# A change to a kernel

A Trainium2 kernel in raw Bass. Each change is traced through the code before it is run; then its result is given, and at the end why.

## The inputs

From the reference program:

~~~python
D_MODEL = 1024
BATCH = 1
SEQ = 512
DEPTH = 2
DEC_BATCH = 8
DEC_SEQ = 1
PAST_LEN = 2048
PAGE_SIZE = 128
EPS = 1e-5
ROPE_THETA = 10000.0
A_HEADS = 8
A_HEAD_DIM = 64
A_WIDTH = A_HEADS * A_HEAD_DIM
A_BRANCHES = ((128, 1), (512, 4), (2048, 16))
A_BUF = 2048
A_QBLOCK = 128
B_HEADS = 4
B_KEY_DIM = 64
B_VAL_DIM = 128
B_QK_WIDTH = B_HEADS * B_KEY_DIM
B_V_WIDTH = B_HEADS * B_VAL_DIM
B_GATE_RANK = 16
B_GATE_TAU = 16.0
B_CHUNK = 64
L0_SPLITS = (A_WIDTH, A_WIDTH, A_WIDTH, B_QK_WIDTH, B_QK_WIDTH, B_V_WIDTH, B_GATE_RANK, B_V_WIDTH)
L0_IN = A_WIDTH * 3 + B_QK_WIDTH * 2 + B_V_WIDTH * 2 + B_GATE_RANK
L0_MIX = A_WIDTH + B_V_WIDTH
C_INNER = 2 * D_MODEL
C_HEAD_DIM = 64
C_HEADS = C_INNER // C_HEAD_DIM
C_GROUPS = 8
C_STATE = 128
C_CONV = 4
C_CONV_DIM = C_INNER + 2 * C_GROUPS * C_STATE
C_CHUNK = 128
L1_IN = C_INNER + C_CONV_DIM + C_HEADS
DT_MIN = 1e-3
DT_MAX = 1e-1
D_FF = 4 * D_MODEL
kernel_name = 'dilated_gla_ssd_hybrid_step'
~~~

The reference program's inputs, by name, type and shape:

~~~text
x_prompt: float32 [1, 512, 1024]
x_sample: float32 [8, 1, 1024]
cache_win_k: float32 [1, 8, 2048, 8, 64]
cache_win_v: float32 [1, 8, 2048, 8, 64]
state_gla: float32 [1, 8, 4, 64, 128]
state_conv: float32 [1, 8, 3, 4096]
state_ssm: float32 [1, 8, 32, 64, 128]
norm_mix: float32 [2, 1024]
norm_mlp: float32 [2, 1024]
norm_final: float32 [1024]
w_in_ab: float32 [1, 1024, 3088]
w_gate_b: float32 [1, 16, 256]
b_gate_b: float32 [1, 256]
w_onorm_b: float32 [1, 128]
w_out_ab: float32 [1, 1024, 1024]
w_in_c: float32 [1, 1024, 6176]
conv_w: float32 [1, 4, 4096]
conv_b: float32 [1, 4096]
dt_bias: float32 [1, 32]
a_log: float32 [1, 32]
d_skip: float32 [1, 32]
w_gnorm_c: float32 [1, 2048]
w_out_c: float32 [1, 2048, 1024]
w_up: float32 [2, 1024, 4096]
w_down: float32 [2, 4096, 1024]
~~~

## The kernel

This version passes the check below. Parts that the changes do not touch are left out, as marked.

~~~python
from contextlib import ExitStack
import numpy as np
import concourse.bass as bass
from concourse import mybir
F32 = mybir.dt.float32
U32 = mybir.dt.uint32
ALU = mybir.AluOpType
ACT = mybir.ActivationFunctionType
AX = mybir.AxisListType.X
P = 128
D = 1024
DC = D // P
TP = 512
NB = 8
T = TP + NB
LO, HI = 256, T - 256
NT = TP // P
EPS = 1e-5
AH, AD = 8, 64
AW = AH * AD
HP = AW // P
WIN = 2048
BRANCHES = ((128, 1), (512, 4), (2048, 16))
NBR = len(BRANCHES)
BH, BK, BV = 4, 64, 128
GP = BH // 2
RANK, TAU, CH = 16, 16.0, 64
NCH = TP // CH
FF = 4096
FC = FF // P
CI = 2048
CG, CHD, CN = 8, 64, 128
CJ = 4
CH_ALL = CG * CJ
# ... lines 35 to 38 left out
PT_AT = [sum(TP - k * P for k in range(kt)) for kt in range(NT)]
PT_COPIES = ((4, PT_AT[0], PT_AT[1]), (5, PT_AT[1], PT_AT[2]), (6, PT_AT[2], PT_AT[3] + P))
RING = 8
SLOTS = 2
SSD_UNITS = 6
# ... lines 44 to 48 left out
U_SSD = U_DOWN0 + DC * (FF // D)
# ... lines 50 to 55 left out
T_GATE = T_ATT + 3 * HP
T_GLA = T_GATE + 1
# ... lines 58 to 63 left out
T_DT = T_NORM2 + 1
# ... lines 65 to 76 left out
class Tally:
# ... lines 78 to 85 left out
    def done(self, ins, sem):
        self.mark(ins, sem)
        if self.round is None:
            self.eng.wait_ge(sem, self.total[id(sem)])
        else:
            n = self.here[id(sem)]
            per = self.per.get(self.name)
            self.eng.wait_ge(sem, n if per is None else self.round * per[id(sem)] + n)
# ... lines 94 to 97 left out
def build(nc, A):
    ctx = ExitStack()
    with ctx:
        sems = {}
        def sem(name):
            if name not in sems:
                sems[name] = ctx.enter_context(nc.semaphore(name))
            return sems[name]
        def sb(name, shape, dt=F32, stack=ctx):
            return stack.enter_context(nc.sbuf_tensor(name, shape, dt))
        def flat(ap):
            names = "abcd"[:len(ap.shape) - 1]
            return ap.rearrange(f"p {' '.join(names)} -> p ({' '.join(names)})")
        B = [ctx.enter_context(nc.psum_tensor(f"bank{i}", [P, 512], F32)) for i in range(8)]
        ring = sb("ring", [P, RING, DC, P])
        h = sb("h", [P, DC, T])
        hn = sb("hn", [P, DC, T])
# ... lines 115 to 122 left out
        wdt = sb("wdt", [P, DC, CH_ALL])
# ... lines 124 to 141 left out
        wonorm = sb("wonorm", [P, 1], stack=a)
        mixT = sb("mixT", [P, DC, T], stack=a)
        samp = sb("samp", [NB, 3, AW], stack=a)
        gath = sb("gath", [P, SLOTS, NBR, AW], stack=a)
        gprod = sb("gprod", [P, NBR, AW], stack=a)
# ... lines 147 to 158 left out
        rg = sb("rg", [P, BH, T], stack=a)
# ... lines 160 to 167 left out
        probs = sb("probs", [P, NT, TP], stack=b0)
        pstat = sb("pstat", [P, 4, NT], stack=b0)
        pt = sb("pt", [P, sum(TP - kt * P for kt in range(NT))], stack=b0)
# ... lines 171 to 181 stand in the diff
        sdec = sb("sdec", [P, GP, NB], stack=b1)
        rows_left = flat(gath[:])
        gst = rows_left[:, 0:(NCH + 1) * P].rearrange("p (c v) -> p c v", v=P)
        ketok = rows_left[:, (NCH + 1) * P:(NCH + 1) * P + TP].rearrange("p (t k) -> p t k", k=P)
        gvtok = rows_left[:, (NCH + 1) * P + TP:(NCH + 1) * P + 3 * TP].rearrange("p (e t v) -> p e t v", e=2, v=P)
        gsamp = sb("gsamp", [NB, 3, P], stack=b1)
        att = sb("att", [P, 2, NT, P], stack=b1)
# ... lines 189 to 239 left out
        copied = [sem("pair0_copied"), sem("pair1_copied")]
        ring_in = [sem(f"ring{s}_in") for s in range(RING)]
# ... lines 242 to 252 left out
        def turns_before(n):
            return n // 2
# ... lines 255 to 264 left out
        def _(sp):
            for i in range(DC // 2):
                sp.dma_start(h[:, 2 * i:2 * i + 2], A["xT"][:, 2 * i:2 * i + 2]).then_inc(x_in[i], 16)
            def load(w, s):
                sp.dma_start(flat(ring[:, s]), A["units"][w]).then_inc(ring_in[s], 16)
# ... lines 270 to 276 left out
            with sp.Fori(1, U_SSD // RING) as i:
                for s in range(RING):
                    sp.wait_ge(units_multiplied, i * RING + (s + 1 - RING))
# ... lines 280 to 300 left out
        def _(pool):
# ... lines 302 to 328 left out
            pool.wait_ge(sem("samp_ready"), HP)
# ... lines 330 to 333 left out
            for gp in range(GP):
# ... lines 335 to 337 left out
                else:
                    pool.wait_ge(sem("o_copied"), AH)
                    pool.wait_ge(sem("v_written"), 16 * HP)
                    pool.wait_ge(sem("k_written"), 16 * HP)
# ... lines 342 to 345 left out
                pool.dma_start(A["pgla"][gp], gst[:, NCH]).then_inc(sem("gla_prompt_out"), 16)
            for n in range(2 * NB - 4):
                cache_copy(U_UP0 + 5 * n)
            pool.wait_ge(units_multiplied, U_SSD)
            def states(g):
                pool.dma_start(flat(ss0[:]), A["ssm0"][g]).then_inc(sem("ssm_in"), 16)
# ... lines 352 to 354 left out
                nc.gpsimd.tensor_tensor(sxdiag, flat(sxdt[:]).unsqueeze(1).to_broadcast((NB, NB, GW)),
                                        deltac[:].unsqueeze(2).to_broadcast((NB, NB, GW)), ALU.mult).then_inc(
# ... lines 357 to 359 left out
                for half in (slice(0, NB // 2), slice(NB // 2, NB)):
                    s = ss0[:, half].rearrange("p b j q -> p (b j) q")
                    decays = sadec[:, half].rearrange("p b j -> p (b j)").unsqueeze(2)
                    nc.gpsimd.tensor_tensor(s, s, decays.to_broadcast((P, NB // 2 * CJ, CHD)), ALU.mult).then_inc(
                        sem("ssm_decayed"), 1)
                pool.wait_ge(sem("ssm_read"), g + 1)
                pool.dma_start(A["ssm1"][g], flat(ss0[:])).then_inc(sem("ssm_out"), 16)
                pool.wait_ge(sem("states_kept"), g + 1)
                pool.dma_start(A["pssm"][g], flat(pssm[:])).then_inc(sem("pssm_out"), 16)
# ... lines 369 to 372 left out
            pool.dma_start(A["pconv"], flat(pconv[:])).then_inc(sem("layer1_out"), 16)
            pool.dma_start(A["sconv"], flat(sconv[:])).then_inc(sem("layer1_out"), 16)
# ... lines 375 to 378 left out
            pool.wait_ge(sem("gla_prompt_out"), 16 * GP)
            pool.wait_ge(sem("gla_state_out"), 16 * GP)
        @block.tensor
        def _(pe):
            mm = nc.tensor.matmul
            def unit(w, n, s, count, src, first=0, last=True, start=True, ready=None, blocks=range(DC), used=True,
                     between=None):
                pe.wait_ge(ring_in[s], count * 16)
                for cols, half in MATMULS:
                    for k in blocks:
                        if ready is not None:
                            pe.wait_ge(*ready(k, cols.start > 0))
                        x = mm(half(n), ring[:, s, k], src[:, first + k, cols],
                               start=start and k == blocks[0], stop=last and k == blocks[-1])
                        if between is not None and not (cols.start and k == blocks[-1]):
                            between(k + DC * (cols.start > 0))
                x.then_inc(units_multiplied if used else sem("parts_multiplied"), 1)
            def bank_free(n, more=0):
                if n >= 2:
                    pe.wait_ge(copied[n % 2], turns_before(n) + more)
            def norm(r, n):
                bank_free(n)
                pe.wait_ge(squares_added, (r + 1) * DC)
                for cols, half in MATMULS:
                    mm(half(n), ones, rstd[:, cols], start=True, stop=True).then_inc(norm_summed, 1)
            def normed(r):
                return lambda k, high: (hn_ready, 2 * DC * r + DC * high + k + 1)
# ... lines 406 to 408 left out
            def project():
# ... lines 410 to 417 left out
                unit(w, n, w % RING, w // RING + 1, hn,
                     ready=normed(0) if w == 0 else None)
            def gates():
                n = T_GATE
                bank_free(n)
                pe.wait_ge(late_consts_in, 16 * len(LATE_CONSTS))
                for cols, half in MATMULS:
                    for k in range(DC):
                        x = mm(half(n)[0:RANK], wglow[:, k], hn[:, k, cols], start=k == 0, stop=k == DC - 1)
                x.then_inc(sem("glow_summed"), 1)
            def rotate(hp):
# ... lines 429 to 436 stand in the diff
                    x.then_inc(sem("rotated"), 1)
            def to_tokens(hp):
                pe.wait_ge(sem("rope_done"), 2 * hp + 2)
                n = T_ATT + 3 * hp + 2
                pe.wait_ge(copied[n % 2], turns_before(n) + 1)
# ... lines 442 to 446 left out
            def scores(hp, e):
                hd = 2 * hp + e
                if e == 1:
                    pe.wait_ge(sem("pt_copied"), hd * len(PT_COPIES))
                rows = slice(AD * e, AD * e + AD)
                for i, j in enumerate(ORDERS[e]):
                    if e == 0 and i == 2:
                        pe.wait_ge(sem("samp_ready"), hp + 1)
                    if e == 1 and i == 3:
                        pe.wait_ge(sem("o_copied"), hd)
                    mm(B[4 + j][:, 0:(j + 1) * P], qr[rows, j * P:(j + 1) * P], kr[rows, 0:(j + 1) * P],
                       start=True, stop=True).then_inc(sem("scored"), 1)
            def mix_values(hp, e):
                hd = 2 * hp + e
                pe.wait_ge(sem("p_ready"), (hd + 1) * NT)
# ... lines 462 to 468 left out
                for kt in range(NT):
                    pe.wait_ge(sem("pt_copied"), hd * len(PT_COPIES) + min(kt, 2) + 1)
                    mm(B[7][AD * e:AD * e + AD, kt * P:TP], vtok[:, kt, AD * e:AD * e + AD],
                       pt[:, PT_AT[kt]:PT_AT[kt] + TP - kt * P], start=kt == 0, stop=kt == NT - 1,
# ... lines 473 to 479 stand in the diff
                    pe.wait_ge(sem("keys_scored"), b - 1)
                mm(B[4 + b % 2][:, 0:AW], selb[:, b, :], samp[:, 0, :], start=True, stop=True).then_inc(
                    sem("sample_q_spread"), 1)
            def sample_rows():
                pe.wait_ge(sem("keys_scored"), NB)
                for i in range(NBR):
                    pe.transpose(B[6][0:NB * AH, i * P:(i + 1) * P], s3[:, i, :], ident[:])
# ... lines 487 to 512 left out
            def gate_logits(gp):
                if gp == 0:
                    pe.wait_ge(copied[T_GATE % 2], turns_before(T_GATE) + 1)
                    pe.wait_ge(sem("pt_copied"), AH * len(PT_COPIES))
                    pe.wait_ge(sem("o_copied"), AH)
                else:
                    pe.wait_ge(sem("gate_folded"), gp)
                for j, cols in enumerate((slice(0, LO), slice(LO, T))):
                    x = mm(B[6 + j][:, 0:cols.stop - cols.start], wgate[:, gp * P:(gp + 1) * P], glow[:, cols],
# ... lines 522 to 527 stand in the diff
                x.then_inc(sem("loga_turned"), 1)
            def gate_sums(gp):
                pe.wait_ge(sem("latok_ready"), gp + 1)
                if gp:
                    pe.wait_ge(sem("sums_copied"), gp)
                for t in range(NT):
                    x = mm(B[7][:, t * P:(t + 1) * P], latok[:, t, :], tri64[:], start=True, stop=True)
                x.then_inc(sem("gates_summed"), 1)
            def gla_tokens(gp):
                if gp == 0:
                    pe.wait_ge(sem("sample_out"), 2)
                else:
                    pe.wait_ge(sem("gla_std"), 2 * gp)
                pe.wait_ge(sem("k_end_ready"), gp + 1)
                for i in range(2):
                    n = T_GLA + 6 * gp + 2 + i
                    pe.wait_ge(copied[n % 2], turns_before(n) + 1)
                for t in range(NT):
                    pe.transpose(B[6][:, t * P:(t + 1) * P], flat(ee[:, gp])[:, t * P:(t + 1) * P], ident[:])
                    pe.transpose(B[7][:, t * P:(t + 1) * P], vg[:, 2 * gp, t * P:(t + 1) * P], ident[:])
                    pe.transpose(B[4][:, t * P:(t + 1) * P], vg[:, 2 * gp + 1, t * P:(t + 1) * P], ident[:])
                for i, src in enumerate((kg[:, gp], vg[:, 2 * gp], vg[:, 2 * gp + 1])):
                    x = pe.transpose(B[5][0:NB, i * P:(i + 1) * P], src[:, TP:T], ident[:])
                x.then_inc(sem("gla_turned"), 1)
# ... lines 552 to 612 left out
                project()
                mix_values(hp, 1)
            for b in range(NB):
# ... lines 616 to 625 stand in the diff
            project()
# ... lines 627 to 633 stand in the diff
            def out_half(j, part):
                n, w = (T_OUT0, T_OUT0B)[part] + j, U_OUT0 + j
                bank_free(n)
                unit(w, n, w % RING, w // RING + 1, mixT, blocks=range(part * HP, (part + 1) * HP), used=part == 1,
                     ready=(lambda k, high: (sem("gla_mixed"), k - HP + 1)) if part == 1 and j == 0 else None)
            gla_tokens(0)
# ... lines 640 to 660 left out
            def mlp(layer, r, t_norm, t_up, t_down, u_up, u_down, load_up):
                norm(r, t_norm)
                def up(i):
                    for s in range(RING):
                        bank_free(t_up + s, i * (RING // 2))
                        unit(i * RING + (u_up + s), t_up + s, s, i + (load_up[s] + 1), hn,
                             ready=normed(r) if isinstance(i, int) and s == 0 else None)
# ... lines 668 to 670 left out
                with pe.Fori(0, DC // 2) as i:
                    for s in range(RING):
                        part = s % (FF // D)
                        n = t_down + s // (FF // D)
                        if part == 0:
                            bank_free(n, i)
                        pe.wait_ge(hidden, layer * FC + (part + 1) * DC)
                        unit(None, n, s, i + (load_up[s] + FC // RING + 1), hid, first=part * DC,
# ... lines 679 to 698 stand in the diff
                    pe.transpose(B[6][:, t * P:(t + 1) * P], conv[:, d, 2, t * P:(t + 1) * P], ident[:])
                for i in range(3):
                    pe.transpose(B[7][0:NB, 32 + i * P:32 + (i + 1) * P], conv[:, d, i, TP:T], ident[:])
                mm(B[7][:, 0:16], tri[:], flat(dag[:, d, 0:NT]), start=True, stop=True)
                mm(B[7][:, 16:32], ones, flat(dag[:, d, 0:NT]), start=True, stop=True)
                mm(B[7][:, 416:448], ones[0:NB], flat(sadg[:, d]), start=True, stop=True).then_inc(
# ... lines 705 to 781 left out
            def ssd_mix(g, d, project, products=2 * DC):
# ... lines 783 to 794 left out
                ssd_intra(g)
                project(4)
# ... lines 797 to 803 stand in the diff
                ssd_mix(i * 2 + 1, 1, lambda j, between=None: ssd_project(i * 2 + 2, j, between))
                ssd_mix(i * 2 + 2, 0, lambda j, between=None: ssd_project(i * 2 + 3, j, between))
            def out_ahead(j, part, between=None):
                n, w = T_OUT1 + j, 2 * j + part
                if part == 0:
                    bank_free(n)
                else:
                    pe.wait_ge(sem("yout_ready"), CG - 1)
                pe.wait_ge(ring_in[w], 16 * (U_SSD // RING + (CG if w < SSD_UNITS else 0) + 1))
# ... lines 813 to 851 left out
        def _(act):
            run = nc.scalar.activation
            tally = Tally(act)
            step = sem("act_step")
            for name in NORM_CONSTS:
                act.dma_start(const_tiles[name][:], A["consts"][name]).then_inc(norm_consts_in, 16)
            def norm(r, n, t_written):
                for k in range(DC):
                    if r == 0:
                        act.wait_ge(x_in[k // 2], 16)
                    else:
                        act.wait_ge(copied[(t_written + k) % 2], turns_before(t_written + k) + 1)
                    run(hn[:, k], h[:, k], ACT.Square).then_inc(squares, 1)
# ... lines 865 to 868 left out
                run(std[:, 0:LO], lo(n), ACT.Sqrt, bias=eps[:, 0:1], scale=1.0 / D).then_inc(std_ready, 1)
                act.wait_ge(norm_summed, 2 * r + 2)
                run(std[:, LO:T], hi(n), ACT.Sqrt, bias=eps[:, 0:1], scale=1.0 / D).then_inc(copied[n % 2], 1)
            def copy_turn(n, dst, units=None, scale=1.0):
                if units is not None:
                    act.wait_ge(units_multiplied, units)
                run(dst[:, 0:LO], lo(n), ACT.Copy, scale=scale).then_inc(step, 1)
                run(dst[:, LO:T], hi(n), ACT.Copy, scale=scale).then_inc(copied[n % 2], 1)
# ... lines 877 to 879 left out
            def copy_next():
                w = at[0]
                if w >= U_OUT0:
                    return
                at[0] += 1
                if w < U_GLA:
                    n, hp, i = T_ATT + w, w // 3, w % 3
                    if hp:
                        if i < 2:
                            act.wait_ge(sem("rotated"), 2 * hp)
                            act.wait_ge(sem("rope_done"), 2 * hp)
                        else:
                            act.wait_ge(sem("v_turned"), hp)
                            act.wait_ge(sem("v_written"), 16 * hp)
                    copy_turn(n, (qraw, kraw, vraw)[i], w + 1, SCALE if i == 0 else 1.0)
                    return
                n, gp, i = T_GLA + w - U_GLA, (w - U_GLA) // 6, (w - U_GLA) % 6
                if w == U_GLA:
                    act.wait_ge(sem("glow_summed"), 1)
                    run(glow[:, 0:LO], lo(T_GATE)[0:RANK], ACT.Copy).then_inc(step, 1)
                    tally.total[id(step)] += 1
                    run(glow[:, LO:T], hi(T_GATE)[0:RANK], ACT.Copy).then_inc(copied[T_GATE % 2], 1)
                if i < 4:
                    copy_turn(n, (qg[:, gp], kg[:, gp], vg[:, 2 * gp], vg[:, 2 * gp + 1])[i], w + 1,
                              BK ** -0.5 if i == 0 else 1.0)
                else:
                    act.wait_ge(units_multiplied, w + 1)
                    run(rg[:, 2 * gp + i - 4, 0:LO], lo(n), ACT.Tanh, scale=0.5).then_inc(step, 1)
                    tally.total[id(step)] += 1
                    run(rg[:, 2 * gp + i - 4, LO:T], hi(n), ACT.Tanh, scale=0.5).then_inc(sem("r_tanh"), 1)
            def exps(hd):
                for i, j in enumerate(ORDERS[hd % 2]):
                    act.wait_ge(sem("masked"), hd * NT + i + 1)
                    run(probs[:, j, 0:(j + 1) * P], probs[:, j, 0:(j + 1) * P], ACT.Exp, bias=pstat[:, 1, j:j + 1],
                        accum_out=pstat[:, 2, j:j + 1]).then_inc(sem("expd"), 1)
            def pt_copies(hd):
                if hd:
                    act.wait_ge(sem("pv_done"), hd * NT)
                for i, (bank, at, end) in enumerate(PT_COPIES):
                    act.wait_ge(sem("p_turned"), hd * len(PT_COPIES) + i + 1)
                    run(pt[:, at:end], B[bank][:, 0:end - at], ACT.Copy).then_inc(sem("pt_copied"), 1)
            for _ in range(3):
                copy_next()
            for hp in range(HP):
# ... lines 924 to 928 left out
                copy_next()
                pt_copies(2 * hp + 1)
            def gate_exp(gp):
                act.wait_ge(sem("gate_folded"), gp + 1)
# ... lines 933 to 960 stand in the diff
            def gla(gp):
                act.wait_ge(sem("gla_turned"), gp + 1)
                tally.done(run(flat(ketok), B[6][:], ACT.Copy), step)
                run(flat(gvtok[:, 0]), B[7][:], ACT.Copy).then_inc(sem("gla_tok_act"), 1)
                copy_next()
                copy_next()
                act.wait_ge(sem("gla_sample_kv"), gp + 1)
                for e in range(2):
                    run(gt[:, 4 + e, 0:TP], B[6 + e][:], ACT.Copy).then_inc(sem("gla_o_copied"), 1)
                copy_next()
                act.wait_ge(sem("gla_sample_out"), gp + 1)
                for e in range(2):
                    tally.done(run(gt[:, 4 + e, TP:T], B[4 + e][:, 0:NB], ACT.Copy), step)
                act.wait_ge(sem("gla_o_copied"), 2 * gp + 2)
                for e in range(2):
                    run(gt[:, 2 + e, :], gt[:, 4 + e, :], ACT.Square).then_inc(sem("gla_squares"), 1)
                copy_next()
                act.wait_ge(sem("gla_squares_summed"), gp + 1)
                for e in range(2):
                    tally.done(run(gt[:, 2 + e, 0:LO], B[4 + 2 * e][:, 0:LO], ACT.Sqrt, bias=eps[:, 0:1],
                                   scale=1.0 / BV), step)
                    run(gt[:, 2 + e, LO:T], B[5 + 2 * e][:, 0:HI], ACT.Sqrt, bias=eps[:, 0:1],
                        scale=1.0 / BV).then_inc(sem("gla_std"), 1)
            for gp in range(GP):
                gla(gp)
            def mlp_up(t_up, u_up, p=0):
                with act.Fori(0, FC // RING) as i:
                    for s in range(RING):
                        act.wait_ge(units_multiplied, i * RING + (u_up + s + 1))
                        run(hid[:, i * RING + s, 0:LO], lo(t_up + s), ACT.Relu).then_inc(sem("relu_low"), 1)
                        run(hid[:, i * RING + s, LO:T], hi(t_up + s), ACT.Relu).then_inc(
                            copied[(t_up + s) % 2], 1)
            norm(1, T_NORM1, T_OUT0B)
            act.wait_ge(sem("gla_prompt_out"), 16 * GP)
            act.wait_ge(sem("gla_state_out"), 16 * GP)
# ... lines 996 to 1000 left out
            run(flat(dts[:, 2]), flat(dts[:, 1]), ACT.Exp).then_inc(sem("dt_expd"), 1)
            ct = Tally(act)
            cstep, mstep = sem("act_conv_step"), sem("act_ssd_step")
            def conv_in(g, j):
                n = T_SSD + j
                act.wait_ge(units_multiplied, g * SSD_UNITS + (U_SSD + j + 1))
# ... lines 1007 to 1010 left out
                run(xe[:, j, 3:3 + LO], lo(n), ACT.Copy).then_inc(cstep, 1)
                run(xe[:, j, 3 + LO:3 + TP], hi(n)[:, 0:LO], ACT.Copy).then_inc(cstep, 1)
                run(xs[:, j, 3, :], hi(n)[:, LO:HI], ACT.Copy).then_inc(copied[n % 2], 1)
# ... lines 1014 to 1021 left out
            def gate(g, d, i):
                n = T_SSD + 4 + i
                act.wait_ge(units_multiplied, g * SSD_UNITS + (U_SSD + 4 + i + 1))
                run(gz[:, d, i, 0:LO], lo(n), ACT.Tanh, scale=0.5).then_inc(cstep, 1)
                run(gz[:, d, i, LO:T], hi(n), ACT.Tanh, scale=0.5).then_inc(sem("z_tanh"), 1)
            def mix(g, d, nxt):
# ... lines 1028 to 1033 left out
                run(flat(sadec[:]), B[7][:, 416:448], ACT.Exp).then_inc(sem("sadec_ready"), 1)
                run(flat(btok[:]), B[6][:], ACT.Copy).then_inc(sem("btok_ready"), 1)
                act.wait_ge(sem("cum_left"), g + 1)
                run(flat(dec[:]), flat(cum[:, 1]), ACT.Exp).then_inc(mstep, 1)
                run(flat(toend[:]), flat(toend[:]), ACT.Exp).then_inc(sem("decay_exps"), 1)
# ... lines 1039 to 1043 left out
                for i, j in enumerate((2, 3, 0, 1)):
                    act.wait_ge(sem("decays_read"), g * 4 + (i + 1))
                    rows = slice(CHD * (j % 2), CHD * (j % 2) + CHD)
                    run(efeat[rows, j // 2, :], B[4 + j][rows, P:TP], ACT.Exp).then_inc(sem("decays_featured"), 1)
                    run(flat(seg[:, j]), flat(seg[:, j]), ACT.Exp).then_inc(sem("seg_expd"), 1)
# ... lines 1049 to 1085 left out
        def _(dve):
            V = nc.vector
            tally = Tally(dve)
            step = sem("vec_step")
# ... lines 1090 to 1095 left out
            def norm(r, n):
# ... lines 1097 to 1100 left out
                for cols, _ in MATMULS:
                    if cols.start == 0:
                        dve.wait_ge(std_ready, r + 1)
                    else:
                        dve.wait_ge(copied[n % 2], turns_before(n) + 1)
# ... lines 1106 to 1123 left out
            def next_gate():
                w = at[0]
                if w >= U_OUT0:
                    return
                at[0] += 1
                i = (w - U_GLA) % 6
                if w < U_GLA or i < 4:
                    return
                n, tile = T_GLA + w - U_GLA, (w - U_GLA) // 6 * 2 + i - 4
                dve.wait_ge(sem("r_tanh"), tile + 1)
                V.scalar_tensor_tensor(rg[:, tile, 0:LO], rg[:, tile, 0:LO], 1.0, lo(n), ALU.add,
                                       ALU.mult).then_inc(sem("r_gated"), 1)
                V.scalar_tensor_tensor(rg[:, tile, LO:T], rg[:, tile, LO:T], 1.0, hi(n), ALU.add,
                                       ALU.mult).then_inc(copied[n % 2], 1)
            def rope(hp):
                if hp:
                    dve.wait_ge(sem("k_written"), 16 * hp)
                for i, (raw, out) in enumerate(((qraw, qr), (kraw, kr))):
                    dve.wait_ge(sem("rotated"), 2 * hp + i + 1)
                    V.tensor_tensor(rt[:, 0, 0:LO], B[4 + 2 * i][:, 0:LO], sin[:, 0:LO], ALU.mult).then_inc(
                        sem("rope_part"), 1)
                    V.tensor_tensor(rt[:, 0, LO:T], B[5 + 2 * i][:, 0:HI], sin[:, LO:T], ALU.mult).then_inc(
# ... lines 1146 to 1155 left out
            def mask(hd):
                if hd:
                    dve.wait_ge(sem("p_turned"), hd * len(PT_COPIES))
                for i, j in enumerate(ORDERS[hd % 2]):
                    w = (j + 1) * P
                    dve.wait_ge(sem("scored"), hd * NT + i + 1)
# ... lines 1162 to 1164 left out
            def normalise(hd):
                for i, j in enumerate(ORDERS[hd % 2]):
                    dve.wait_ge(sem("expd"), hd * NT + i + 1)
# ... lines 1168 to 1173 left out
                do(V.tensor_copy(mixT[rows, hp, 0:TP], B[7][rows, :]), "o_copied")
# ... lines 1175 to 1192 left out
                do(V.scalar_tensor_tensor(e, x, -1.0, x, ALU.mult, ALU.min), "gate_folded")
            def log_gate(gp):
                x, e, s, s2, p, t = (gt[:, i] for i in range(6))
                dve.wait_ge(sem("gate_expd"), gp + 1)
                log1p_tail(e, s, s2, p, t)
                do(V.tensor_scalar(x, x, 0.0, 1.0 / TAU, ALU.min, ALU.mult))
                do(V.scalar_tensor_tensor(loga[:, gp], p, -2.0 / TAU, x, ALU.mult, ALU.add), "loga_ready")
            def gate_decays(gp):
# ... lines 1201 to 1208 stand in the diff
                dve.wait_ge(sem("sample_q_spread"), b + 1)
                dve.wait_ge(sem(f"gathered{b % SLOTS}"), 16 * NBR * (b // SLOTS + 1))
                do(V.tensor_tensor(gprod[:], gath[:, b % SLOTS], B[4 + b % 2][:].unsqueeze(1).to_broadcast((P, NBR, AW)),
                                   ALU.mult))
                do(V.tensor_reduce(s3[:, :, b * AH:(b + 1) * AH],
                                   gprod[:].rearrange("p i (k d) -> p i k d", k=AH), AX, ALU.add), "keys_scored")
                if b == 1:
                    dve.wait_ge(sem("v_written"), 16 * HP)
# ... lines 1217 to 1232 stand in the diff
            do(V.tensor_copy(vrep, B[7][0:NB * AH, :]))
            do(V.tensor_tensor_reduce(kscr, B[4][0:NB * AH, :], krep, 1.0, 0.0, ALU.mult, ALU.add,
                                      sst[:, 1:2]))
            do(V.tensor_reduce(sst[:, 0:1], B[6][0:NB * AH, 0:NBR * P], AX, ALU.max))
            do(V.tensor_tensor(sst[:, 0:1], sst[:, 0:1], sst[:, 1:2], ALU.max))
            do(V.tensor_scalar(sst[:, 2:3], sst[:, 0:1], -1.0, None, ALU.mult), "sample_max")
            next_gate()
            dve.wait_ge(sem("sample_expd"), 1)
            do(V.scalar_tensor_tensor(sst[:, 5:6], sst[:, 4:5], float(NBR), sst[:, 3:4], ALU.mult, ALU.add))
            do(V.reciprocal(sst[:, 6:7], sst[:, 5:6]))
            do(V.scalar_tensor_tensor(sst[:, 7:8], sst[:, 4:5], float(NBR), sst[:, 6:7], ALU.mult, ALU.mult))
            do(V.tensor_scalar(sdiag[:], ident[0:NB * AH, 0:NB * AH], sst[:, 7:8], None, ALU.mult))
# ... lines 1245 to 1250 stand in the diff
            mixed = B[5][:, 0:HP * NB * 2].rearrange("p (a b e) -> p a b e", a=HP, b=NB)
            for e in range(2):
                rows = slice(AD * e, AD * e + AD)
                do(V.tensor_copy(mixT[rows, 0:HP, TP:T], mixed[rows, :, :, e]), "sample_out")
            def scaled(gp):
                for i in range(2):
                    n = T_GLA + 6 * gp + i
                    dve.wait_ge(copied[n % 2], turns_before(n) + 1)
                if gp:
                    dve.wait_ge(sem("gla_out"), gp)
                dve.wait_ge(sem("decays_ready"), gp + 1)
# ... lines 1262 to 1270 stand in the diff
                dve.wait_ge(sem("gla_tok_act"), gp + 1)
                for e2 in range(2):
# ... lines 1273 to 1279 stand in the diff
                       "gla_masked" if e2 else None)
                dve.wait_ge(sem("gla_added"), gp + 1)
                for ch in range(NCH):
                    add = B[4 + ch % 2][:, (ch // 2) * P:(ch // 2 + 1) * P]
                    last = "gla_chained" if ch == NCH - 1 else None
                    if ch == 0:
                        do(V.tensor_copy(gst[:, 1], add))
# ... lines 1287 to 1312 stand in the diff
                    sem("h_low"), 1)
                V.tensor_tensor(h[:, block_of_h, LO:T], h[:, block_of_h, LO:T], hi(n), ALU.add).then_inc(
                    copied[n % 2], 1)
            def mlp(r, t_norm, t_up, t_down, u_down, up_turns):
                norm(r, t_norm)
                with dve.Fori(0, FC // RING) as i:
                    for s in range(RING):
                        dve.wait_ge(copied[(t_up + s) % 2], i * (RING // 2) + (turns_before(t_up + s) + 1))
# ... lines 1321 to 1323 left out
                with dve.Fori(0, DC // 2) as i:
                    for s in range(2):
                        residual(t_down + s, i * 2 + s, i * RING + (u_down + (s + 1) * (FF // D)))
                        add_square(r + 1, i * 2 + s)
            def halves(*blocks):
# ... lines 1329 to 1342 stand in the diff
                add_square(1, j)
            mlp(1, T_NORM1, T_UP0, T_DOWN0, U_DOWN0, FC)
            norm(2, T_NORM2)
            dve.wait_ge(sem("dt_summed"), 1)
            bank = B[2 * (T_DT % 2)]
# ... lines 1348 to 1351 left out
            ins = V.tensor_tensor(dts[0:NB, 0, NT], bank[0:NB, NT * CH_ALL:(NT + 1) * CH_ALL], dtb[0:NB], ALU.add)
            ins.then_inc(copied[T_DT % 2], 1)
            dve.wait_ge(copied[T_DT % 2], turns_before(T_DT) + 1)
# ... lines 1355 to 1365 left out
            def cdo(ins, name=None):
                conv_tally.done(ins, cstep if name is None else sem(name))
            def mdo(ins, name=None):
                mix_tally.done(ins, mstep if name is None else sem(name))
# ... lines 1370 to 1378 left out
            def taps(g, d, j):
                n = T_SSD + j
                dve.wait_ge(copied[n % 2], g * (SSD_UNITS // 2) + (turns_before(n) + 1))
# ... lines 1382 to 1405 left out
            def gate(g, d, i):
                n = T_SSD + 4 + i
                dve.wait_ge(sem("z_tanh"), g * 2 + (i + 1))
                V.scalar_tensor_tensor(gz[:, d, i, 0:LO], gz[:, d, i, 0:LO], 1.0, lo(n), ALU.add,
                                       ALU.mult).then_inc(sem("z_low"), 1)
                V.scalar_tensor_tensor(gz[:, d, i, LO:T], gz[:, d, i, LO:T], 1.0, hi(n), ALU.add,
                                       ALU.mult).then_inc(copied[n % 2], 1)
            def normed(g, d):
                dve.wait_ge(sem("y_std"), g + 1)
                norm_tally.start("normed", g)
                norm_tally.done(V.reciprocal(yrstd[:], ystd[:]), nstep)
                for i in range(2):
                    norm_tally.done(V.scalar_tensor_tensor(yout[:, g * 2 + i], yT[:, i], pg[:, d, 22 + i:23 + i],
                                                           yrstd[:], ALU.mult, ALU.mult),
                                    sem("yout_ready") if i else nstep)
                norm_tally.end()
            norm_tally, nstep = Tally(dve), sem("vec_norm_step")
            norm_tally.per["normed"] = {id(nstep): 2, id(sem("yout_ready")): 1}
# ... lines 1424 to 1427 left out
            def mix(g, d, nxt, prev):
# ... lines 1429 to 1497 left out
                for t in range(NT):
# ... lines 1499 to 1502 left out
                    mdo(V.tensor_tensor(std1[:], st[:, t - 1], dec[:, t].unsqueeze(2).to_broadcast((P, CJ, CHD)),
                                        ALU.mult))
                    mdo(V.tensor_tensor(st[:, t] if t < NT - 1 else pssm[:], std1[:], add, ALU.add),
                        "states_kept" if t == NT - 1 else None)
# ... lines 1507 to 1513 stand in the diff
                    mdo(V.tensor_tensor(yT[:, i, 0:TP], yT[:, i, 0:TP], B[6 + i][:], ALU.add),
                        "y_read" if i else None)
# ... lines 1516 to 1522 left out
                n = T_SSD + 5
                dve.wait_ge(copied[n % 2], g * (SSD_UNITS // 2) + (turns_before(n) + 1))
# ... lines 1525 to 1530 stand in the diff
                    gate(nxt, 1 - d, 1)
                mix_tally.end()
# ... lines 1533 to 1595 left out
    for gp in range(GP):
# ... lines 1597 to 1672 left out
~~~

## The check

Each version is built for the chip and then run in the instruction-level simulator with its race detector on. The run must end, and the outputs must be finite and agree with the reference within bounds. A version can fail by a data race, a semaphore race, a deadlock, NaN or inf, wrong values, a read of memory that it has not written, or a refusal by the build. The simulator fills memory that was never written with NaN and refuses most reads of bytes that still belong to an earlier tile.

## Change 1, to the kernel above

~~~diff
--- before.py
+++ after.py
@@ -171,11 +171,10 @@
         b0.close()
         b1 = ExitStack()
         gt = sb("gt", [P, 6, T], stack=b1)
-        vdiag = gt[0:NB, 2:6].rearrange("p i t -> p (i t)")[:, 0:2 * NB * P].rearrange(
-            "p (e b v) -> p e b v", e=2, b=NB)
+        vdiag = sb("vdiag", [NB, 2, NB, P], stack=b1)
         loga = sb("loga", [P, GP, T], stack=b1)
-        latok = sb("latok", [P, NT, P], stack=b1)
-        bT = sb("bT", [P, NCH, CH], stack=b1)
+        latok = gprod[:, 0].rearrange("p (t k) -> p t k", k=P)
+        bT = gprod[:, 1].rearrange("p (c t) -> p c t", c=NCH)
         eb = sb("eb", [P, GP, NCH, CH], stack=b1)
         enb = sb("enb", [P, GP, NCH, CH], stack=b1)
         ee = sb("ee", [P, GP, NCH, CH], stack=b1)
@@ -429,8 +428,9 @@
                 for i, (raw, n) in enumerate(((qraw, T_ATT + 3 * hp), (kraw, T_ATT + 3 * hp + 1))):
                     pe.wait_ge(copied[n % 2], turns_before(n) + 1)
                     if hp and not i:
+                        pe.wait_ge(sem("pt_copied"), 2 * hp * len(PT_COPIES))
+                    elif hp:
                         pe.wait_ge(sem("o_copied"), 2 * hp)
-                        pe.wait_ge(sem("pt_copied"), 2 * hp * len(PT_COPIES))
                     for j, cols in enumerate((slice(0, LO), slice(LO, T))):
                         x = mm(B[4 + 2 * i + j][:, 0:cols.stop - cols.start], rotm[:], raw[:, cols],
                                start=True, stop=True)
@@ -473,7 +473,6 @@
                        skip_group_check=True).then_inc(sem("pv_done"), 1)
             def sample_q(b):
                 if b < 2:
-                    pe.wait_ge(sem("o_copied"), AH)
                     pe.wait_ge(sem("pt_copied"), AH * len(PT_COPIES))
                     pe.wait_ge(sem("samp_ready"), HP)
                 else:
@@ -522,6 +521,7 @@
                            start=True, stop=True)
                 x.then_inc(sem("gate_logits"), 1)
             def gate_turn(gp):
+                pe.wait_ge(sem("gate_folded"), GP)
                 pe.wait_ge(sem("loga_ready"), gp + 1)
                 for t in range(NT):
                     x = pe.transpose(B[6][:, t * P:(t + 1) * P], loga[:, gp, t * P:(t + 1) * P], ident[:])
@@ -616,10 +616,6 @@
                 sample_q(b)
                 if b == 1:
                     gate_logits(0)
-                elif b == 4:
-                    gate_turn(0)
-                elif b == 5:
-                    gate_sums(0)
                 if b % 2:
                     project()
             sample_rows()
@@ -627,7 +623,9 @@
             sample_cols()
             gate_logits(1)
             sample_mix()
+            gate_turn(0)
             project()
+            gate_sums(0)
             gate_turn(1)
             project()
             gate_sums(1)
@@ -679,20 +677,10 @@
                              start=part == 0, last=part == FF // D - 1)
             mlp(0, 1, T_NORM1, T_UP0, T_DOWN0, U_UP0, U_DOWN0, [U_UP0 // RING] * RING)
             norm(2, T_NORM2)
-            n = T_DT
-            bank_free(n)
-            for t in range(NT + 1):
-                if t in (0, LO // P):
-                    pe.wait_ge(*normed(2)(DC - 1, t > 0))
-                cols = slice(t * P, (t + 1) * P) if t < NT else slice(TP, T)
-                out = B[2 * (n % 2)][0:cols.stop - cols.start, t * CH_ALL:(t + 1) * CH_ALL]
-                for k in range(DC):
-                    x = mm(out, hn[:, k, cols], wdt[:, k, :], start=k == 0, stop=k == DC - 1)
-            x.then_inc(sem("dt_summed"), 1)
-            def ssd_project(g, j, between=None):
+            def ssd_project(g, j, between=None, ready=None):
                 n = T_SSD + j
                 bank_free(n, g * (SSD_UNITS // 2))
-                unit(None, n, j, g + (U_SSD // RING + 1), hn, between=between)
+                unit(None, n, j, g + (U_SSD // RING + 1), hn, between=between, ready=ready)
             def ssd_tokens(g, d):
                 pe.wait_ge(sem("conv_ready"), g + 1)
                 for t in range(NT):
@@ -797,7 +785,16 @@
                 ssd_inter(g, d)
                 project(5)
                 ssd_norm(g)
-            for j in range(SSD_UNITS):
+            ssd_project(0, 0, ready=normed(2))
+            n = T_DT
+            bank_free(n)
+            for t in range(NT + 1):
+                cols = slice(t * P, (t + 1) * P) if t < NT else slice(TP, T)
+                out = B[2 * (n % 2)][0:cols.stop - cols.start, t * CH_ALL:(t + 1) * CH_ALL]
+                for k in range(DC):
+                    x = mm(out, hn[:, k, cols], wdt[:, k, :], start=k == 0, stop=k == DC - 1)
+            x.then_inc(sem("dt_summed"), 1)
+            for j in range(1, SSD_UNITS):
                 ssd_project(0, j)
             ssd_mix(0, 0, lambda j, between=None: ssd_project(1, j, between))
             with pe.Fori(0, (CG - 2) // 2) as i:
@@ -933,28 +930,26 @@
                 run(gt[:, 1, :], gt[:, 1, :], ACT.Exp).then_inc(sem("gate_expd"), 1)
             def gate_tokens(gp):
                 act.wait_ge(sem("loga_turned"), gp + 1)
-                run(flat(latok[:]), B[6][:], ACT.Copy).then_inc(sem("latok_ready"), 1)
+                run(flat(latok), B[6][:], ACT.Copy).then_inc(sem("latok_ready"), 1)
             def gate_decays(gp):
                 act.wait_ge(sem("sums_copied"), gp + 1)
-                tally.done(run(flat(eb[:, gp]), flat(bT[:]), ACT.Exp), step)
-                tally.done(run(flat(enb[:, gp]), flat(bT[:]), ACT.Exp, scale=-1.0), step)
+                tally.done(run(flat(eb[:, gp]), flat(bT), ACT.Exp), step)
+                tally.done(run(flat(enb[:, gp]), flat(bT), ACT.Exp, scale=-1.0), step)
                 tally.done(run(sdec[:, gp], loga[:, gp, TP:T], ACT.Exp), step)
                 act.wait_ge(sem("gate_left"), gp + 1)
                 run(flat(ee[:, gp]), flat(ee[:, gp]), ACT.Exp).then_inc(sem("decays_ready"), 1)
             gate_exp(0)
-            copy_next()
-            copy_next()
-            gate_tokens(0)
-            copy_next()
-            gate_decays(0)
-            copy_next()
+            for b in range(1, NB, 2):
+                copy_next()
             copy_next()
             act.wait_ge(sem("sample_max"), 1)
             tally.done(run(flat(sexp[:]), B[6][0:NB * AH, 0:NBR * P], ACT.Exp, bias=sst[:, 2:3],
                            accum_out=sst[:, 3:4]), step)
             run(sst[:, 4:5], sst[:, 1:2], ACT.Exp, bias=sst[:, 2:3]).then_inc(sem("sample_expd"), 1)
             gate_exp(1)
+            gate_tokens(0)
             copy_next()
+            gate_decays(0)
             gate_tokens(1)
             copy_next()
             gate_decays(1)
@@ -1201,8 +1196,8 @@
                 dve.wait_ge(sem("gates_summed"), gp + 1)
                 if gp:
                     dve.wait_ge(sem("decays_ready"), gp)
-                do(V.tensor_copy(flat(bT[:]), B[7][:]), "sums_copied")
-                do(V.tensor_tensor(ee[:, gp], bT[:, :, CH - 1:CH].to_broadcast((P, NCH, CH)), bT[:], ALU.subtract),
+                do(V.tensor_copy(flat(bT), B[7][:]), "sums_copied")
+                do(V.tensor_tensor(ee[:, gp], bT[:, :, CH - 1:CH].to_broadcast((P, NCH, CH)), bT, ALU.subtract),
                    "gate_left")
             dve.wait_ge(late_consts_in, 16 * len(LATE_CONSTS))
             for b in range(NB):
@@ -1217,16 +1212,7 @@
                     dve.wait_ge(sem("k_written"), 16 * HP)
                     do(V.memset(att[:], 0.0))
                     fold_gate(0)
-                elif b == 2:
-                    log_gate(0)
-                    next_gate()
-                elif b == 4:
-                    next_gate()
-                elif b == 5:
-                    gate_decays(0)
-                elif b == 6:
-                    next_gate()
-                elif b == 7:
+                if b in (2, 4, 6, 7):
                     next_gate()
             dve.wait_ge(sem("sample_rows_ready"), 1)
             do(V.tensor_tensor(krep, B[5][0:NB * AH, :], ownhead[:], ALU.mult))
@@ -1245,6 +1231,7 @@
             do(V.tensor_scalar(flat(sexp[:]), flat(sexp[:]), sst[:, 6:7], None, ALU.mult), "sample_probs")
             dve.wait_ge(sem("sample_probs_turned"), 1)
             do(V.tensor_copy(flat(spt[:]), B[4][:, 0:NBR * NB * AH]), "spt_copied")
+            log_gate(0)
             fold_gate(1)
             log_gate(1)
             dve.wait_ge(sem("sample_mixed"), 1)
@@ -1262,9 +1249,7 @@
                 do(V.tensor_tensor(gt[:, 0, 0:TP], qg[:, gp, 0:TP], flat(eb[:, gp]), ALU.mult))
                 do(V.tensor_tensor(gt[:, 1, 0:TP], kg[:, gp, 0:TP], flat(enb[:, gp]), ALU.mult))
                 do(V.tensor_tensor(flat(ee[:, gp]), kg[:, gp, 0:TP], flat(ee[:, gp]), ALU.mult), "k_end_ready")
-            def gla(gp, after_tokens, after_chain, after_step, between_norms):
-                if gp:
-                    dve.wait_ge(sem("gla_prompt_out"), 16 * gp)
+            def gla_tokens(gp):
                 dve.wait_ge(sem("gla_turned"), gp + 1)
                 do(V.tensor_copy(flat(gvtok[:, 1]), B[4][:]))
                 do(V.tensor_copy(flat(gsamp[:]), B[5][0:NB, 0:3 * P]))
@@ -1273,7 +1258,9 @@
                     do(V.tensor_tensor(vdiag[:, e2], gsamp[:, 1 + e2].unsqueeze(1).to_broadcast((NB, NB, P)),
                                        delta[:].unsqueeze(2).to_broadcast((NB, NB, P)), ALU.mult),
                        "gla_tokens_ready" if e2 else None)
-                after_tokens()
+            def gla_states(gp):
+                if gp:
+                    dve.wait_ge(sem("gla_prompt_out"), 16 * gp)
                 dve.wait_ge(sem("gla_att"), gp + 1)
                 for e2 in range(2):
                     do(V.copy_predicated(att[:, e2], mask64[:].unsqueeze(1).to_broadcast((P, NT, P)), B[6 + e2][:].rearrange("p (t q) -> p t q", t=NT)),
@@ -1287,26 +1274,23 @@
                     else:
                         do(V.scalar_tensor_tensor(gst[:, ch + 1], gst[:, ch], eb[:, gp, ch, CH - 1:CH], add,
                                                   ALU.mult, ALU.add), last)
-                after_chain()
+            def gla_step(gp):
                 dve.wait_ge(sem("gla_sample_kv"), gp + 1)
                 dve.wait_ge(sem("gla_state_in"), 16 * (gp + 1))
                 for b in range(NB):
                     do(V.scalar_tensor_tensor(gs0[:, b], gs0[:, b], sdec[:, gp, b:b + 1],
                                               B[4 + b // 4][:, (b % 4) * P:(b % 4 + 1) * P], ALU.mult, ALU.add),
                        "gla_stepped" if b == NB - 1 else None)
-                after_step()
-                for e2 in range(2):
-                    hd = 2 * gp + e2
-                    dve.wait_ge(sem("gla_std"), hd + 1)
-                    do(V.reciprocal(gt[:, 2 + e2], gt[:, 2 + e2]))
-                    do(V.scalar_tensor_tensor(gt[:, 4 + e2], gt[:, 4 + e2], wonorm[:, 0:1], gt[:, 2 + e2],
-                                              ALU.mult, ALU.mult))
-                    if e2 == 0:
-                        between_norms()
-                    n = T_GLA + 6 * gp + 4 + e2
-                    dve.wait_ge(copied[n % 2], turns_before(n) + 1)
-                    do(V.scalar_tensor_tensor(mixT[:, HP + hd], gt[:, 4 + e2], 0.5, rg[:, hd], ALU.mult,
-                                              ALU.mult), "gla_mixed")
+            def gla_normed(gp, e2):
+                hd = 2 * gp + e2
+                dve.wait_ge(sem("gla_std"), hd + 1)
+                do(V.reciprocal(gt[:, 2 + e2], gt[:, 2 + e2]))
+                do(V.scalar_tensor_tensor(gt[:, 4 + e2], gt[:, 4 + e2], wonorm[:, 0:1], gt[:, 2 + e2],
+                                          ALU.mult, ALU.mult))
+                n = T_GLA + 6 * gp + 4 + e2
+                dve.wait_ge(copied[n % 2], turns_before(n) + 1)
+                do(V.scalar_tensor_tensor(mixT[:, HP + hd], gt[:, 4 + e2], 0.5, rg[:, hd], ALU.mult,
+                                          ALU.mult), "gla_mixed")
             def residual(n, block_of_h, units, done=units_multiplied):
                 dve.wait_ge(done, units)
                 V.tensor_tensor(h[:, block_of_h, 0:LO], h[:, block_of_h, 0:LO], lo(n), ALU.add).then_inc(
@@ -1329,14 +1313,29 @@
                 for j in blocks:
                     residual(T_OUT0 + j, j, j + 1, sem("parts_multiplied"))
             next_gate()
+            gate_decays(0)
+            scaled(0)
+            next_gate()
             gate_decays(1)
+            gla_tokens(0)
             next_gate()
-            scaled(0)
-            def step0():
-                scaled(1)
-                halves(0)
-            gla(0, next_gate, next_gate, step0, lambda: halves(1))
-            gla(1, lambda: halves(2, 3), lambda: halves(4), lambda: halves(5), lambda: halves(6, 7))
+            gla_states(0)
+            next_gate()
+            gla_step(0)
+            scaled(1)
+            halves(0)
+            gla_normed(0, 0)
+            halves(1)
+            gla_tokens(1)
+            gla_normed(0, 1)
+            halves(2, 3)
+            gla_states(1)
+            halves(4)
+            gla_step(1)
+            halves(5, 6)
+            gla_normed(1, 0)
+            halves(7)
+            gla_normed(1, 1)
             do(V.memset(rstd[:], 0.0))
             for j in range(DC):
                 residual(T_OUT0B + j, j, U_OUT0 + j + 1)
@@ -1507,7 +1506,6 @@
                 if nxt is not None:
                     finish(nxt, 1 - d, 3)
                     finish_samples(nxt, 1 - d)
-                    gate(nxt, 1 - d, 0)
                 else:
                     ahead(1)
                 for i in range(2):
@@ -1525,6 +1523,8 @@
                 for i in range(2):
                     mdo(V.scalar_tensor_tensor(yT[:, i], yT[:, i], 0.5, gz[:, d, i], ALU.mult, ALU.mult),
                         "y_gated" if i else None)
+                if nxt is not None:
+                    gate(nxt, 1 - d, 0)
                 dve.wait_ge(sem("y_squared"), g + 1)
                 mdo(V.tensor_tensor(ysq[:, 0], ysq[:, 0], ysq[:, 1], ALU.add), "ysq_ready")
                 if nxt is not None:
~~~

### Trace

**Step 1. The hunks in order.**
- `vdiag` leaves `gt[0:NB, 2:6]` for its own tensor [8, 2, 8, 128]. `latok` and `bT` become views of `gprod[:, 0]` and `gprod[:, 1]`.
- PE `rotate`: for `hp > 0`, `pt_copied` is waited before i=0 (B4, B5) and `o_copied` before i=1 (B6, B7).
- `sample_q`: the `o_copied` wait is dropped for b < 2 (B4, B5).
- `gate_turn` gains `gate_folded >= GP`. `gate_turn(0)` and `gate_sums(0)` move from b=4, 5 to after `sample_mix`.
- The dt product (bank of `T_DT`) moves after SSD unit 0, which takes `ready=normed(2)`.
- ACT: `gate_tokens(0)` and `gate_decays(0)` move after `gate_exp(1)`.
- DVE: `log_gate(0)` moves after `spt_copied`; `gate_decays(0)` leaves b=5.
- DVE `gla` is cut into `gla_tokens`, `gla_states`, `gla_step`, `gla_normed`, and the calls are reordered, with `scaled(0)` before `gate_decays(1)`.
- DVE SSD: `gate(nxt, 1 - d, 0)` moves behind `y_gated`.

**Step 2. Shapes and space.** `gprod[:, 0]` is [P, 512], and (t k) = 4×128 and (c t) = 8×64 both fit. `vdiag` costs 2·8·128·4 = 8192 bytes per partition; `latok` and `bT` give back 2·2048. Growth is 4096 bytes. The total cannot be formed, because many allocations are left out.

**Step 3. Who still uses `gprod` when `latok` is written?** DVE writes and reads it for b = 0..7. `krep`, `vrep` and `kscr` are defined in omitted lines and may be views of it. The ACT write of `latok` waits `loga_turned`, raised by PE after `sample_mix()` in program order. The PSUM page says matmuls start and complete in program order, so a `vrep` read in `sample_mix` is over. `bT` is written after `gates_summed`, which is later still. Under the printed lines this closes.

**Step 4. `rotate` and `sample_q`.** At hp=1, i=0: `pt_copied >= 6` says ACT has read B4, B5, B6 for heads 0 and 1. The output goes to B4, B5. At i=1: `o_copied >= 2` frees B7. For hp=3 the values are 18 and 6. In `sample_q(0)` and `sample_q(1)` only B4 and B5 are written, freed by `pt_copied >= 24`. `gate_logits(0)`, which writes B7, keeps `pe.wait_ge(sem("o_copied"), AH)`. No bank is exposed here.

**Step 5. `gt` between `fold_gate(0)` and `log_gate(0)`.** Slots 0 and 1 now hold the folded gate across the sample work. `log_gate(0)` waits `gate_expd >= 1` and precedes `fold_gate(1)` on DVE, so the overwrite follows the use. Whether any sample scratch is a view of `gt` lies in omitted lines.

**Step 6. `gate_turn(0)` on B6.** `gate_logits(1)` leaves results in B6, B7. `gate_turn` waits `gate_folded >= 2`, raised by `fold_gate(1)`, so both banks have been folded. DVE reaches that fold before it waits for `sample_mixed`, so no cycle forms.

**Step 7. The new order in the gate chain, by hand.**
PE: `gate_turn(0)` (B6), `project()`, `gate_sums(0)` (B7, `latok_ready >= 1`), `gate_turn(1)` (B6), `project()`, `gate_sums(1)` (B7, `latok_ready >= 2`, `sums_copied >= 1`), then `gla_tokens(0)`.
ACT: `gate_tokens(0)`, copy, `gate_decays(0)`, `gate_tokens(1)`, copy, `gate_decays(1)`, `gla(0)`.
DVE: `gate_decays(0)`, `scaled(0)`, `next_gate()`, `gate_decays(1)`, `gla_tokens(0)`.
Deadlock? `gate_decays(0)` on DVE needs `gates_summed` 1, which needs `latok_ready` 1, which ACT gives first. `scaled(0)` needs `decays_ready` 1, which ACT gives after `gate_left` 1. `gates_summed` 2 needs ACT `gate_tokens(1)`, behind ACT `gate_decays(0)`. All advance. The copy count before `sample_max` remains five, and `next_gate` keeps its four calls after the samples.

**Step 8. B7 after `gate_sums(1)`.** PE writes `B[7][:, t * P:(t + 1) * P]` for t = 0..3 and raises `gates_summed` to 2. The reader is DVE in `gate_decays(1)`: `do(V.tensor_copy(flat(bT), B[7][:]), "sums_copied")`, raising it to 2. What makes the next PE write of B7 wait for that read?

The next write is in PE `gla_tokens(0)`: `pe.transpose(B[7][:, t * P:(t + 1) * P], vg[:, 2 * gp, ...])`. Its waits for gp=0 are:
- `sample_out >= 2`, raised by DVE before any `gate_decays`;
- `k_end_ready >= 1`, raised by the last line of `scaled(0)`;
- `copied` for turns `T_GLA + 2` and `T_GLA + 3`, projection turns that have nothing to do with B7.

Before the change DVE ran `gate_decays(1)` and only then `scaled(0)`, so `k_end_ready` 1 carried the fact that B7 had been copied. Now `scaled(0)` comes first, and `k_end_ready` reaches 1 before `gate_decays(1)` even begins. `gate_sums(1)` waits only `sums_copied >= 1`, which is the gp=0 copy. No wait on `sums_copied >= 2` stands in PE's printed path.

**Step 9. Could another edge order them?** PE's `latok_ready >= 2` orders it behind ACT's B6 read in `gate_tokens(1)`, not behind DVE. PE itself raises `gates_summed` 2, on which the DVE read depends, and then goes straight on: a B6 transpose, then the first B7 transpose. The DVE copy of 512 columns starts on the same event. `k_end_ready` may have been 1 for some time, since ACT runs `gate_tokens(1)` only after its last `gate_decays(0)` work and DVE's `scaled(0)` runs beside it. The pair is an unordered PSUM read and write of one bank, in all four quadrants. The PSUM page calls a TensorE write beside a VectorE read of one bank and quadrant a collision, with wrong data for the reader. The gap is real.

**Step 10. The rest, briefly.** DVE `gla_tokens(1)` writes `gvtok[:, 1]`, `gsamp` and `vdiag`, while the `gst` rewrite keeps its `gla_prompt_out` wait in `gla_states(1)`. It waits `gla_turned` 2, whose PE side needs `gla_std` 2, available from ACT, so no cycle is seen. `normed(2)` on unit 0 walks k = 0..7 low and high, hence all of `hn` is ready before the dt product. `gate(nxt, 1 - d, 0)` moves later and keeps its `z_tanh` wait; surrounding lines are partly omitted, and the printed ones show no cycle.

**Step 11. Weighing.** Steps 3, 5 and 10 leave only unseen lines. Step 8 is a lost ordering on printed lines: the moved `scaled(0)` raises `k_end_ready` before `gate_decays(1)` has read B7, and PE overwrites B7 with `vg` transposes. Wrong `bT` values for gp=1 could follow, but a race detector should meet the unordered pair first. The forecast is a data race on B7.

Verdict before the run: it fails with a data race (chance of passing: 4 in 100).

### Result

The version failed with a data race.

~~~text
PsumBankConflict: PSUM bank conflict (core 0): DVE READ(bank7) and the earlier PE WRITE(bank7) both use PSUM bank 7, partitions 0-31, and nothing orders them: the earlier instruction is PE instruction #706 and engine DVE is only synchronized with PE instructions through #695.
Prior Instruction I-1490 :  PE Matmult out=[dt.float32@bank7_set+384:[[512, 128], [1, 128]]] in=[dt.float32@ident_set:[[128, 128], [1, 128]], dt.float32@vg_set+384:[[2080, 128], [1, 128]]] start_tensor_calc=True stop_tensor_calc=True is_transpose=True tile_size=(128, 128) tile_position=(0, 0) 
Current Instruction I-5884 : DVE TensorCopy wait:S[decays_ready]>=1 out=[dt.float32@gprod_set+512:[[1536, 128], [1, 512]]] in=[dt.float32@bank7_set:[[512, 128], [1, 512]]]  update:S[sums_copied]++1
~~~

## Trying a fix

Steps 8 and 9 found it: PE #706, I-1490, is the `vg` transpose for t = 3, eleventh after #695, the `gates_summed` matmul; DVE I-5884 is the `gate_decays(1)` copy. `gla_tokens(0)` needs `sums_copied >= GP`; waiting there keeps the moved `scaled(0)`.

~~~diff
--- before.py
+++ after.py
@@ -536,4 +536,5 @@
             def gla_tokens(gp):
                 if gp == 0:
+                    pe.wait_ge(sem("sums_copied"), GP)
                     pe.wait_ge(sem("sample_out"), 2)
                 else:
~~~

`sums_copied` 2 is raised after the DVE read of B7, so every transpose follows it. DVE reaches that read after `scaled(0)` and two calls of `next_gate`, as many as `k_end_ready` already needed before the change, so no deadlock is expected. The remaining risk is a hidden fault in the reordered `gla` parts or sample scratch in left-out lines. Chance of passing: 82 in 100.

The patched version passed the check.

The run confirms that the one added wait orders the `gate_decays(1)` read before the next write of B7, and that no second fault fails the check; the patched version was not run on a chip. The patch cures the fault and keeps the whole change. It gives up only the overlap of the copy with the B6 transpose that comes first; a wait just before the first B7 transpose would also do.

## Why change 1 failed

The deciding rule is on the PSUM page of the Trainium skill: two engines must not access one bank and quadrant at the same time, so a semaphore has to keep their accesses apart. Before the change, `gate_decays(1)` ran ahead of `scaled(0)` on DVE, with the `do` waits between, so `k_end_ready` 1 implied that B7 had been copied. By that page a chip can meet the fault too, with `PSUM_COLLISION` and wrong read data; a late copy would also take `vg` values as gate sums.

The trace in hindsight. Step 8 decided it, and the run of the patched version bears it out. Recounted: 8192 bytes for `vdiag` less 4096 gives 4096 growth; `pt_copied` 6, 18 and 24; five `copy_next` calls before `sample_max`. Steps 3, 5 and part of 10 rested on left-out lines: the definitions of `krep`, `vrep` and `kscr`, sample scratch in `gt`, and the lines around the moved SSD gate. The pass of the patched version, which keeps all of these, settles those doubts for the checker only. The trace named no second fault, and none showed.

To carry over. When calls are reordered on one engine, list each wait elsewhere on a semaphore that the moved call raises, and check which earlier accesses, to a PSUM bank or to other memory, that wait silently covered before another engine uses the bank or writes those bytes again.
